# A change to a kernel

A Trainium2 kernel in Tile for eight cores. Each change is traced through the code before it is run; then its result is given, and at the end why.

## The inputs

From the reference program:

~~~python
D_MODEL = 1024
BATCH = 1
SEQ = 256
DEPTH = 2
HEAD_DIM = 64
MIX_WIDTH = D_MODEL
DIFF_WIDTH = MIX_WIDTH // 2
MOBA_WIDTH = MIX_WIDTH - DIFF_WIDTH
DIFF_HEADS = DIFF_WIDTH // (2 * HEAD_DIM)
DIFF_V_DIM = 2 * HEAD_DIM
MOBA_HEADS = MOBA_WIDTH // HEAD_DIM
PROJ_WIDTH = 3 * DIFF_WIDTH + 3 * MOBA_WIDTH
N_BIAS_HEADS = DIFF_HEADS + MOBA_HEADS
D_FF = ((8 * D_MODEL // 3 + 127) // 128) * 128
CONV_WIDTH = 3
DIFF_Q_BLOCK = 128
MOBA_BLOCK = 256
MOBA_TOPK = 3
MOBA_Q_CHUNK = 64
REL_BUCKETS = 32
REL_MAX_EXACT = REL_BUCKETS // 2
REL_MAX_DISTANCE = 1024
NORM_EPS = 1e-6
kernel_name = "hymba_diffattn_moba_convffn_trunk"
_drawn_inputs = setup_float32
def setup_float32(seed: int = 0) -> dict:
    key = jax.random.key(0)
    ks = jax.random.split(key, 14)
    f32 = jnp.float32
    nrm = lambda k, s: jax.random.normal(k, s, f32)
    resid = (2 * DEPTH) ** -0.5
    return {
        'x': nrm(ks[0], (BATCH, SEQ, D_MODEL)),
        'ln_attn_g': 1.0 + 0.02 * nrm(ks[1], (DEPTH, D_MODEL)),
        'w_in': nrm(ks[2], (DEPTH, D_MODEL, PROJ_WIDTH)) * D_MODEL ** -0.5,
        'qk_norm_g': 1.0 + 0.02 * nrm(ks[3], (DEPTH, 4, HEAD_DIM)),
        'diff_lambda': 0.1 * nrm(ks[4], (DEPTH, 4, HEAD_DIM)),
        'diff_subln_g': 1.0 + 0.02 * nrm(ks[5], (DEPTH, DIFF_V_DIM)),
        'w_out': nrm(ks[6], (DEPTH, MIX_WIDTH, D_MODEL)) * MIX_WIDTH ** -0.5 * resid,
        'ln_ffn_g': 1.0 + 0.02 * nrm(ks[7], (DEPTH, D_MODEL)),
        'w_up': nrm(ks[8], (DEPTH, D_MODEL, 2 * D_FF)) * D_MODEL ** -0.5,
        'conv_w': nrm(ks[9], (DEPTH, CONV_WIDTH, 2 * D_FF)) * CONV_WIDTH ** -0.5,
        'conv_b': 0.02 * nrm(ks[10], (DEPTH, 2 * D_FF)),
        'w_down': nrm(ks[11], (DEPTH, D_FF, D_MODEL)) * D_FF ** -0.5 * resid,
        'rel_bias': 0.5 * nrm(ks[12], (REL_BUCKETS, N_BIAS_HEADS)),
    }
def setup_float32(seed=0):
    import zlib
    import numpy as np
    out = dict(_drawn_inputs(seed))
    spreads = {}
    factors = {'ln_attn_g': 4.034,
     'qk_norm_g': 5.848,
     'diff_subln_g': 7.175,
     'ln_ffn_g': 4.862,
     'conv_b': 4.899}
    for name, (base, spread) in spreads.items():
        noise = np.random.default_rng([zlib.crc32(name.encode()), seed]).standard_normal(out[name].shape)
        drawn = base * np.exp(spread * noise) if base else spread * noise
        out[name] = __import__('jax').numpy.asarray(drawn.astype(out[name].dtype))
    for name, factor in factors.items():
        out[name] = (out[name] * factor).astype(out[name].dtype)
    return out
def setup_inputs():
    return {k: jnp.asarray(v).astype(jnp.bfloat16) for k, v in setup_float32(0).items()}
~~~

## The kernel

This version passes the check below.

~~~python
import math
import numpy as np
import ml_dtypes
import concourse.bass as bass
import concourse.tile as tile
from concourse import mybir
BF = mybir.dt.bfloat16
FP = mybir.dt.float16
F32 = mybir.dt.float32
AF = mybir.ActivationFunctionType
OP = mybir.AluOpType
AX = mybir.AxisListType
EPS = 1e-6
NEG = -1.0e30
MT = [(0, 128), (128, 128), (256, 96)]
def input_shard_spec():
    c8 = ("core_a", "core_b", "hbm")
    return {"w_out": (None, None, c8), "w_down": (None, c8, None)}
def _bucket(n):
    n = np.maximum(n, 0)
    nf = np.maximum(n, 16).astype(np.float32)
    large = 16 + (np.log(nf / np.float32(16)) / np.float32(math.log(1024 / 16)) * np.float32(16)).astype(np.int32)
    large = np.minimum(large, 31)
    return np.where(n < 16, n, large)
def _consts():
    c = np.zeros((128, 640), np.float32)
    c[:, 0:128] = np.eye(128)
    c[0:64, 128:192] = 1.0 / 64
    c[64:128, 192:256] = 1.0 / 64
    c[:, 256:384] = 1.0 / 1024
    c[:, 384:512] = 1.0 / 128
    c[:, 512:640] = np.fliplr(np.eye(128))
    e = np.zeros((33, 384), np.float32)
    for j in range(384):
        dist = 255 - j
        if dist >= 0:
            e[int(_bucket(np.array([dist]))[0]), j] = 1.0
        else:
            e[32, j] = NEG
    f = np.zeros((2, 128, 264), np.float32)
    f[0, :, 0:256] = 1.0
    f[1, :, 0:64] = 1.0
    f[1, :, 192:256] = 1.0
    f[0, :, 256], f[0, :, 257], f[0, :, 258] = 1.0, -0.5, 0.0
    f[1, :, 256], f[1, :, 257], f[1, :, 258] = 0.0, 0.0, 1.0
    return c.astype(ml_dtypes.bfloat16), e.astype(ml_dtypes.bfloat16), f.astype(ml_dtypes.bfloat16)
def kernel(tc, ins, outs):
    nc = tc.nc
    x_in, w_in, w_out, w_up, w_down = ins["x"], ins["w_in"], ins["w_out"], ins["w_up"], ins["w_down"]
    out = outs[0]
    V, A, T, G = nc.vector, nc.scalar, nc.tensor, nc.gpsimd
    np_c, np_e, np_f = _consts()
    c_dram = nc.inline_tensor(np_c, "consts_a")
    e_dram = nc.inline_tensor(np_e, "consts_e")
    f_dram = nc.inline_tensor(np_f, "consts_f")
    pid = nc.sync.partition_id()
    c4 = pid % 4
    g4 = pid // 4
    cbase = c4 * 128 + g4 * 1536
    apid = nc.scalar.partition_id()
    ac4, ag4 = apid % 4, apid // 4
    gpid = nc.gpsimd.partition_id()
    gg4 = gpid // 4
    scr = nc.dram_tensor("bias_scr", [2, 384], BF)
    LAM0 = [0.8 - 0.6 * math.exp(-0.3 * i) for i in range(2)]
    with tc.sbuf_pool(name="sb", bufs=1) as P, tc.psum_pool(name="ps", bufs=7) as PS, tc.psum_pool(name="pw", bufs=1) as PW, tc.sbuf_pool(name="wk", bufs=2) as W:
        A.preload_act_table_set("natural_log_exp_and_others")
        def ps(shape, dtype=F32):
            return PS.tile(shape, dtype, name="ps", tag="ps")
        def wt(shape, dtype, name):
            return W.tile(shape, dtype, name=name, tag=name)
        def bc(ap, axis, n):
            shp = list(ap.shape)
            if axis == 1:
                return ap.rearrange("p (o t) -> p o t", o=1).to_broadcast([shp[0], n, shp[1]])
            return ap.rearrange("p (t o) -> p t o", o=1).to_broadcast([shp[0], shp[1], n])
        D, DA, DG = nc.sync.dma_start, nc.scalar.dma_start, nc.gpsimd.dma_start
        xtok = P.tile([128, 2, 1024], BF, name="xtok")
        xsl = P.tile([128, 2, 128], BF, name="xsl")
        win = [P.tile([128, 3, 8, 128], BF, name=f"win{l}") for l in range(2)]
        wo = [P.tile([128, 8, 128], BF, name=f"wo{l}") for l in range(2)]
        wup = [P.tile([128, 8, 2, 352], BF, name=f"wup{l}") for l in range(2)]
        wdn = [P.tile([128, 3, 1024], BF, name=f"wdn{l}") for l in range(2)]
        cst = P.tile([128, 640], BF, name="cst")
        fcs = P.tile([128, 264], BF, name="fcs")
        rows = P.tile([8, 128], BF, name="rows")
        rowg = P.tile([16, 128], BF, name="rowg")
        rows2 = P.tile([6, 128], BF, name="rows2")
        lamr = P.tile([128, 2, 4, 64], BF, name="lamr")
        esel = P.tile([33, 384], BF, name="esel")
        relb = P.tile([32, 4], BF, name="relb")
        cw = P.tile([16, 352], BF, name="cw")
        cb = P.tile([128, 2, 2, 352], BF, name="cb")
        bsel = P.tile([33, 2], BF, name="bsel")
        bias = P.tile([128, 2, 256], BF, name="bias")
        ident, blk64, on1k, on128, flip = (cst[:, 128 * i:128 * i + 128] for i in range(5))
        def load_win(l, s):
            return D(out=win[l][:, s], in_=w_in[l, :, bass.ds(cbase + 512 * s, 128)].rearrange("(t p) c -> p t c", p=128))
        def load_wo(l):
            return D(out=wo[l][:], in_=w_out[l].rearrange("(t p) c -> p t c", p=128))
        def load_up(l, g, hf):
            return D(out=wup[l][:, 4 * hf:4 * hf + 4, g, :], in_=w_up[l, 512 * hf:512 * hf + 512, bass.ds(pid * 352 + 2816 * g, 352)].rearrange("(t p) c -> p t c", p=128))
        def load_dn(l, t):
            o, n = MT[t]
            return D(out=wdn[l][0:n, t, :], in_=w_down[l, o:o + n])
        V.memset(cw[:], 0.0)
        V.memset(bsel[32:33, :], 1.0)
        epsb = P.tile([128, 1], F32, name="epsb")
        V.memset(epsb[:], EPS)
        eps2 = P.tile([128, 1], F32, name="eps2")
        V.memset(eps2[:], EPS * EPS)
        epsf = P.tile([128, 128], F32, name="epsf")
        V.memset(epsf[:], EPS)
        eps8 = P.tile([128, 2, 128], BF, name="eps8")
        V.tensor_copy(eps8[:, 0, :], epsf[:])
        V.tensor_tensor(eps8[:, 1, :], epsf[:], eps8[:, 0, :], op=OP.subtract)
        one8 = P.tile([128, 128], BF, name="one8")
        V.memset(one8[:], 1.0)
        G.memset(cb[:], 0.0)
        ub = [P.tile([128, 2, 258], FP, name=f"ub{t}") for t in range(3)]
        for t in range(3):
            V.memset(ub[t][:, :, 0:2], 0.0)
        D(out=xtok[:, 0], in_=x_in[0, 0:128])
        D(out=cst[:], in_=c_dram[:, :])
        D(out=rowg[:], in_=ins["ln_attn_g"].rearrange("l (k p) -> (l k) p", p=128))
        DA(out=relb[:, 0:1], in_=ins["rel_bias"][:, bass.ds(ac4, 1)])
        DA(out=relb[:, 1:3], in_=ins["rel_bias"][:, bass.ds(ac4 * 2 + 4, 2)])
        DA(out=fcs[:], in_=f_dram[bass.ds(ag4, 1)].rearrange("o p f -> (o p) f"))
        DA(out=esel[:], in_=e_dram[:, :])
        D(out=xtok[:, 1], in_=x_in[0, 128:256])
        for s in (1, 0, 2):
            load_win(0, s)
        for d in range(2):
            DG(out=rows[:, 64 * d:64 * d + 64], in_=ins["qk_norm_g"].rearrange("l i d -> (l i) d"))
        for g in range(2):
            DG(out=cw[8 * g:8 * g + 6, :], in_=ins["conv_w"][:, :, bass.ds(gpid * 352 + 2816 * g, 352)].rearrange("l j c -> (l j) c"))
        DG(out=lamr[:], in_=ins["diff_lambda"][:, :, :].partition_broadcast(128))
        DG(out=rows2[4:6, :], in_=ins["diff_subln_g"][:, :])
        DG(out=xsl[:], in_=x_in[0, :, bass.ds(gpid * 128, 128)].rearrange("(a p) c -> p a c", p=128))
        DG(out=rows2[0:2, :], in_=ins["ln_attn_g"][:, bass.ds(gpid * 128, 128)])
        DG(out=rows2[2:4, :], in_=ins["ln_ffn_g"][:, bass.ds(gpid * 128, 128)])
        for g in range(2):
            DG(out=cb[0:1, :, g, :], in_=ins["conv_b"][:, bass.ds(gpid * 352 + 2816 * g, 352)].rearrange("(o l) c -> o l c", o=1))
        yT = [[P.tile([128, 8, 128], FP, name=f"yT{l}{a}") for a in range(2)] for l in range(2)]
        x2T = [[P.tile([128, 8, 128], BF, name=f"x2T{l}{a}") for a in range(2)] for l in range(2)]
        st2 = [[P.tile([128, 128], BF, name=f"st2{l}{a}") for a in range(2)] for l in range(2)]
        rb = [[P.tile([128, 8, 128], BF, name=f"rb{l}{a}") for a in range(2)] for l in range(2)]
        x3T = [P.tile([128, 8, 128], BF, name=f"x3T{a}") for a in range(2)]
        st3 = [P.tile([128, 128], BF, name=f"st3{a}") for a in range(2)]
        oall = [P.tile([128, 1024], BF, name=f"oall{a}") for a in range(2)]
        for t in sum(st2, []) + st3:
            G.memset(t[:], 0.0)
        stats = sum(st2, []) + st3
        shared = sum(yT, []) + sum(x2T, []) + sum(st2, []) + sum(rb, []) + x3T + st3 + oall
        idf = P.tile([128, 128], FP, name="idf")
        gA = P.tile([128, 16], F32, name="gA")
        gT = P.tile([128, 48], F32, name="gT")
        flg = P.tile([128, 8], F32, name="flg")
        fd, nh, fm = flg[:, 0:1], flg[:, 1:2], flg[:, 2:3]
        gqk = P.tile([128, 2], F32, name="gqk")
        cf = P.tile([128, 2], F32, name="cf")
        subg = P.tile([128, 2], F32, name="subg")
        dg = P.tile([128, 2, 2, 3, 3, 128], BF, name="dg")
        cwT = P.tile([128, 3, 16], F32, name="cwT")
        vmask = fcs[:, 0:256].rearrange("p (m e) -> p m e", m=2)
        kn = [P.tile([128, 256], FP, name=f"kn{l}") for l in range(2)]
        vm = [P.tile([128, 2, 2, 128], FP, name=f"vm{l}") for l in range(2)]
        xg0 = [P.tile([128, 8, 128], FP, name=f"xg0{a}") for a in range(2)]
        gate_on = {}
        def hold(name, ins_):
            gate_on[name] = ins_.ins
        def after(dma, name):
            tc.add_manual_dep(dma.ins, gate_on[name].name, mybir.DependencyInfo(mybir.DependencyClass.Sync, mybir.DependencyReason.DATA), reason="load pacing")
        with tc.collective(replica_groups=[list(range(8))], shared_outs=[t[0:8] if t in stats else t[:] for t in shared], sems=len(shared)) as cc, tc.manual_schedule(engines={mybir.EngineType.PE, mybir.EngineType.Activation, mybir.EngineType.DVE, mybir.EngineType.Pool, mybir.EngineType.SP}):
            sems = list(cc.sems)
            def exchange(dst, src, pattern, rearr=False):
                s = sems.pop(0)
                if rearr:
                    n = cc.remote_dma_broadcast_einops(dst, src, remote_sem=s, rearrange=pattern)
                else:
                    n = cc.remote_dma_broadcast_einops(dst, src, remote_sem=s, repeat=pattern)
                cc.wait_inc(s, n, acquire=[dst])
            def warm(n):
                for _ in range(n):
                    pw = PW.tile([128, 512], F32, name="pw", tag="pw")
                    T.matmul(pw[:], lhsT=ident, rhs=cst[:, 0:512], start=True, stop=True)
            def setup_bias():
                V.tensor_copy(idf[:], ident)
                tr = ps([128, 16], BF)
                T.transpose(tr[:], rowg[:], ident[0:16, 0:16])
                V.tensor_copy(gA[:], tr[:])
                V.tensor_copy(flg[:], fcs[:, 256:264])
                bt = P.tile([32, 2], F32, name="bt")
                V.tensor_scalar(bt[:], relb[:, 1:3], flg[0:32, 2:3], None, op0=OP.mult)
                for i in range(2):
                    V.scalar_tensor_tensor(bsel[0:32, i:i + 1], relb[:, 0:1], flg[0:32, 0:1], bt[:, i:i + 1], op0=OP.mult, op1=OP.add)
                bv = ps([2, 384])
                T.matmul(bv[:], lhsT=bsel[:], rhs=esel[:], start=True, stop=True)
                bvs = P.tile([2, 384], BF, name="bvs")
                V.tensor_copy(bvs[:], bv[:])
                D(out=scr[:, :], in_=bvs[:])
                s_ap = scr[:, :]
                D(out=bias[:], in_=bass.AP(s_ap.tensor, s_ap.offset, [[1, 128], [384, 2], [1, 256]]))
            def setup_qk():
                trb = ps([128, 8], BF)
                T.transpose(trb[:], rows[:], ident[0:8, 0:8])
                V.tensor_copy(gT[:, 0:8], trb[:])
                yield 0.2
                gg = P.tile([128, 4], F32, name="gg")
                for i in range(4):
                    V.scalar_tensor_tensor(gg[:, i:i + 1], gT[:, 2 * i:2 * i + 1], 0.125, gT[:, 2 * i + 1:2 * i + 2], op0=OP.mult, op1=OP.mult)
                for l in range(2):
                    V.tensor_scalar(gg[:, 2 * l + 1:2 * l + 2], gg[:, 2 * l + 1:2 * l + 2], fm, None, op0=OP.mult)
                    V.scalar_tensor_tensor(gqk[:, l:l + 1], gg[:, 2 * l:2 * l + 1], fd, gg[:, 2 * l + 1:2 * l + 2], op0=OP.mult, op1=OP.add)
            def setup_lam():
                lp = P.tile([128, 2, 2, 64], F32, name="lp")
                V.tensor_tensor(lp[:], lamr[:, :, 0::2, :], lamr[:, :, 1::2, :], op=OP.mult)
                yield 0.4
                ls = P.tile([128, 4], F32, name="ls")
                V.tensor_reduce(ls[:], lp[:].rearrange("p l i d -> p (l i) d"), axis=AX.X, op=OP.add)
                yield 0.4
                le = P.tile([128, 4], F32, name="le")
                A.activation(le[:], ls[:], AF.Exp)
                yield 0.3
                for l in range(2):
                    V.scalar_tensor_tensor(cf[:, l:l + 1], le[:, 2 * l + 1:2 * l + 2], -LAM0[l], le[:, 2 * l:2 * l + 1], op0=OP.add, op1=OP.subtract)
                    V.scalar_tensor_tensor(cf[:, l:l + 1], cf[:, l:l + 1], fd, fm, op0=OP.mult, op1=OP.add)
            def setup_out():
                trb = ps([128, 6], BF)
                T.transpose(trb[:], rows2[:], ident[0:6, 0:6])
                V.tensor_copy(gT[:, 32:38], trb[:])
                yield 0.2
                for l in range(2):
                    V.tensor_scalar(subg[:, l:l + 1], gT[:, 36 + l:37 + l], 1.0 - LAM0[l], None, op0=OP.mult)
                    V.scalar_tensor_tensor(subg[:, l:l + 1], subg[:, l:l + 1], fd, fm, op0=OP.mult, op1=OP.add)
            def setup_conv():
                for t, (o, n) in enumerate(MT):
                    tr2 = ps([128, 16], BF)
                    T.transpose(tr2[0:n, :], cw[:, o:o + n], ident[0:16, 0:16])
                    V.tensor_copy(cwT[0:n, t, :], tr2[0:n, :])
            def conv_diag(l, t):
                o, n = MT[t]
                for g in range(2):
                    for j in range(3):
                        c = 8 * g + 3 * l + j
                        V.tensor_scalar(dg[0:n, l, g, t, j, 0:n], ident[0:n, 0:n], cwT[0:n, t, c:c + 1], None, op0=OP.mult)
                    yield 0.4
            def norm_in(a):
                htok = wt([128, 1024], FP, f"htok{a}")
                ssq = wt([128, 1], F32, f"ssq{a}")
                A.activation(htok[:], xtok[:, a, :], AF.Square, accum_out=ssq[:])
                lnx = wt([128, 1], F32, f"lnx{a}")
                A.activation(lnx[:], ssq[:], AF.Ln, scale=1.0 / 1024, bias=epsb[:])
                rx = wt([128, 1], F32, f"rx{a}")
                A.activation(rx[:], lnx[:], AF.Exp, scale=-0.5)
                yield 1.8
                V.tensor_scalar(htok[:], xtok[:, a, :], rx[:], None, op0=OP.mult)
                yield 0.4
                for hf in range(2):
                    tp = ps([128, 4, 128], FP)
                    for k in range(4):
                        T.transpose(tp[:, k, :], htok[:, (4 * hf + k) * 128:(4 * hf + k + 1) * 128], idf[:])
                    V.tensor_tensor(xg0[a][:, 4 * hf:4 * hf + 4, :], tp[:], bc(gA[:, 4 * hf:4 * hf + 4], 2, 128), op=OP.mult)
                    yield 0.6
            def attn(l, a):
                nk = a + 1
                tok = slice(128 * a, 128 * a + 128)
                wi = win[l]
                xT = xg0[a] if l == 0 else x3T[a]
                pkq = ps([128, 2, 128])
                for i, s in enumerate((1, 0)):
                    for k in range(8):
                        mm = T.matmul(pkq[:, i, :], lhsT=wi[:, s, k, :], rhs=xT[:, k, :], start=k == 0, stop=k == 7)
                        if i == 0 and k == 0:
                            hold(f"attn{l}{a}", mm)
                yield 0.9
                ksq = wt([128, 2, 128], FP if l == 0 else BF, f"ksq{l}{a}")
                A.activation(ksq[:], pkq[:], AF.Square)
                pv = ps([128, 128])
                for k in range(8):
                    T.matmul(pv[:], lhsT=xT[:, k, :], rhs=wi[:, 2, k, :], start=k == 0, stop=k == 7)
                yield 0.5
                pn_ = ps([128, 2, 128])
                if l:
                    mt = ps([128, 1])
                    mm = T.matmul(mt[:], lhsT=st3[a][:], rhs=one8[:, 0:1], start=True, stop=True)
                    hold(f"stat3{a}", mm)
                    for i in range(2):
                        T.matmul(pn_[:], lhsT=eps8[:, i, :], rhs=bc(st3[a][:], 1, 2), start=i == 0, stop=False)
                T.matmul(pn_[:], lhsT=blk64, rhs=ksq[:], start=l == 0, stop=True)
                if l == 0:
                    V.tensor_tensor(vm[l][:, a], bc(pv[:], 1, 2), vmask, op=OP.mult)
                yield 0.3
                rkq = wt([128, 2, 128], F32, f"rkq{a}")
                A.activation(rkq[:], pn_[:], AF.Ln, bias=(eps2 if l else epsb)[:])
                if l:
                    rt = wt([128, 2], F32, f"rt{a}")
                    A.activation(rt[:, 0:1], mt[:], AF.Ln, bias=epsb[:])
                yield 0.6
                A.activation(rkq[:], rkq[:], AF.Exp, scale=-0.5)
                if l:
                    A.activation(rt[:, 1:2], rt[:, 0:1], AF.Exp, scale=-0.5)
                yield 0.55
                V.tensor_tensor(kn[l][:, tok], pkq[:, 0, :], rkq[:, 0, :], op=OP.mult)
                qn = wt([128, 128], FP, f"qn{a}")
                V.scalar_tensor_tensor(qn[:], pkq[:, 1, :], gqk[:, l:l + 1], rkq[:, 1, :], op0=OP.mult, op1=OP.mult)
                scs = []
                for m in range(2):
                    sc = ps([128, 128 * nk])
                    T.matmul(sc[:], lhsT=flip, rhs=bias[:, m, 128 * (1 - a):256], start=True, stop=False)
                    scs.append(sc)
                yield 0.6
                for m in range(2):
                    T.matmul(scs[m][:], lhsT=qn[64 * m:64 * m + 64, :], rhs=kn[l][64 * m:64 * m + 64, 0:128 * nk], start=False, stop=True)
                yield 0.25
                if l:
                    V.scalar_tensor_tensor(vm[l][:, a], bc(pv[:], 1, 2), rt[:, 1:2], vmask, op0=OP.mult, op1=OP.mult)
                pes, sms = [], []
                for m in range(2):
                    nmx = wt([128, 1], F32, f"nmx{m}{a}")
                    V.tensor_reduce(nmx[:], scs[m][:], axis=AX.X, op=OP.max, negate=True)
                    yield 0.3
                    pe = wt([128, 128 * nk], FP, f"pe{m}{a}")
                    sm = wt([128, 1], F32, f"sm{m}{a}")
                    A.activation(pe[:], scs[m][:], AF.Exp, bias=nmx[:], accum_out=sm[:])
                    pes.append(pe)
                    sms.append(sm)
                yield 0.35
                pts = []
                for m in range(2):
                    rec = wt([128, 1], F32, f"rec{m}{a}")
                    V.reciprocal(rec[:], sms[m][:])
                    pn = wt([128, 128 * nk], FP, f"pn{m}{a}")
                    if m == 0:
                        V.tensor_scalar(pn[:], pes[m][:], rec[:], None, op0=OP.mult)
                    else:
                        V.tensor_scalar(pn[:], pes[m][:], rec[:], cf[:, l:l + 1], op0=OP.mult, op1=OP.mult)
                    yield 0.25
                    tp = ps([128, nk, 128], FP)
                    for kt in range(nk):
                        T.transpose(tp[:, kt, :], pn[:, kt * 128:(kt + 1) * 128], idf[:])
                    pt = wt([128, nk, 128], FP, f"pt{m}{a}")
                    pts.append((pt, tp))
                for m in range(2):
                    yield 0.2
                    if m == 0:
                        V.tensor_copy(pts[m][0][:], pts[m][1][:])
                    else:
                        A.copy(pts[m][0][:], pts[m][1][:])
                yield 0.3
                py = ps([128, 128])
                for m in range(2):
                    for kt in range(nk):
                        T.matmul(py[:], lhsT=vm[l][:, kt, m, :], rhs=pts[m][0][:, kt, :], start=m + kt == 0, stop=m == 1 and kt == nk - 1)
                yield 0.3
                ysq = wt([128, 128], BF, f"ysq{a}")
                A.activation(ysq[:], py[:], AF.Square)
                yield 0.35
                pyn = ps([128, 128])
                T.matmul(pyn[:], lhsT=on128, rhs=ysq[:], start=True, stop=True)
                yield 0.2
                ry = wt([128, 128], F32, f"ry{a}")
                A.activation(ry[:], pyn[:], AF.Ln, bias=epsb[:])
                yield 0.35
                A.activation(ry[:], ry[:], AF.Exp, scale=nh)
                yield 0.4
                ys = wt([128, 128], FP, f"ys{a}")
                V.scalar_tensor_tensor(ys[:], py[:], subg[:, l:l + 1], ry[:], op0=OP.mult, op1=OP.mult)
                yield 0.3
                exchange(yT[l][a][:], ys[:], "R p f -> S p R f")
                yield 1.7
            resid = {}
            def send_x(px, gcol, xdst, sdst, key):
                xs = wt([128, 128], BF, f"xs{key[-1]}")
                V.tensor_scalar(xs[:], px[:], gT[:, gcol:gcol + 1], None, op0=OP.mult)
                sq = wt([128, 128], BF, f"sq{key[-1]}")
                A.activation(sq[:], px[:], AF.Square)
                yield 0.3
                exchange(xdst, xs[:], "R p f -> S p R f")
                pst = ps([1, 128])
                T.matmul(pst[:], lhsT=on1k[:, 0:1], rhs=sq[:], start=True, stop=True)
                yield 0.2
                srow = wt([1, 128], BF, f"srow{key[-1]}")
                V.tensor_copy(srow[:], pst[:])
                yield 0.25
                exchange(sdst, srow[:], "R p f -> S (R p) f")
                hi = P.tile([128, 128], BF, name=f"hi{key}")
                lo = P.tile([128, 128], BF, name=f"lo{key}")
                A.copy(hi[:], px[:])
                yield 0.4
                V.tensor_tensor(lo[:], px[:], hi[:], op=OP.subtract)
                resid[key] = (hi, lo)
            def proj(l, a):
                px = ps([128, 128])
                if l == 0:
                    T.matmul(px[:], lhsT=xsl[:, a, :], rhs=ident, start=True, stop=False)
                else:
                    for i in range(2):
                        T.matmul(px[:], lhsT=ident, rhs=resid[f"m{a}"][i][:], start=i == 0, stop=False)
                for h in range(8):
                    mm = T.matmul(px[:], lhsT=wo[l][:, h, :], rhs=yT[l][a][:, h, :], start=False, stop=h == 7)
                    if h == 0:
                        hold(f"proj{l}{a}", mm)
                yield 0.55
                yield from send_x(px, 34 + l, x2T[l][a][:], st2[l][a][0:8], f"p{l}{a}")
                yield 0.9
            def ffn(l, a):
                xT = x2T[l][a]
                act = wt([128, 3, 128], BF, f"act{a}")
                lo = 2 + 128 * a
                pus, pcs = [], []
                rr = wt([128, 128], F32, f"rr{a}")
                def silu(t):
                    n = MT[t][1]
                    pc = pcs[t]
                    ee = wt([128, 128], F32, f"ee{a}")
                    A.activation(ee[0:n], pc[0:n, 0, :], AF.Exp, scale=-1.0)
                    yield 0.35
                    e1 = wt([128, 128], F32, f"e1{a}")
                    V.tensor_scalar(e1[0:n], ee[0:n], 1.0e18, 1.0, op0=OP.min, op1=OP.add)
                    yield 0.2
                    A.activation(ee[0:n], e1[0:n], AF.Ln)
                    yield 0.35
                    A.activation(e1[0:n], ee[0:n], AF.Exp, scale=-1.0)
                    yield 0.35
                    ag = wt([128, 128], F32, f"ag{a}")
                    V.tensor_tensor(ag[0:n], pc[0:n, 0, :], e1[0:n], op=OP.mult)
                    V.tensor_tensor(act[0:n, t, :], pc[0:n, 1, :], ag[0:n], op=OP.mult)
                def conv(t):
                    o, n = MT[t]
                    V.tensor_tensor(ub[t][0:n, :, lo:lo + 128], pus[t][0:n], bc(rr[0:n], 1, 2), op=OP.mult)
                    yield 0.35
                    pc = ps([128, 2, 128])
                    pcs.append(pc)
                    for g in range(2):
                        T.matmul(pc[0:n, g, :], lhsT=cb[:, l, g, o:o + n], rhs=one8[:], start=True, stop=False)
                        for j in range(3):
                            T.matmul(pc[0:n, g, :], lhsT=dg[0:n, l, g, t, j, 0:n], rhs=ub[t][0:n, g, 128 * a + j:128 * a + j + 128], start=False, stop=j == 2)
                def up(t):
                    o, n = MT[t]
                    pu = ps([128, 2, 128])
                    pus.append(pu)
                    for g in range(2):
                        for k in range(8):
                            mm = T.matmul(pu[0:n, g, :], lhsT=wup[l][:, k, g, o:o + n], rhs=xT[:, k, :], start=k == 0, stop=k == 7)
                            if t == 0 and g == 0 and k == 0:
                                hold(f"ffn{l}{a}", mm)
                up(0)
                yield 0.4
                pst = ps([128, 128])
                mm = T.matmul(pst[:], lhsT=one8[:], rhs=st2[l][a][:], start=True, stop=True)
                hold(f"stat2{l}{a}", mm)
                yield 0.5
                A.activation(rr[:], pst[:], AF.Ln, bias=epsb[:])
                yield 0.4
                up(1)
                A.activation(rr[:], rr[:], AF.Exp, scale=-0.5)
                yield 0.35
                yield from conv(0)
                up(2)
                yield 0.5
                yield from conv(1)
                yield 0.1
                yield from silu(0)
                yield from conv(2)
                yield from silu(1)
                yield from silu(2)
                yield 0.35
                part = wt([128, 8, 128], BF, f"part{a}")
                for i in range(4):
                    pd = ps([128, 2, 128])
                    for m in range(2):
                        mm = 2 * i + m
                        for t, (o, n) in enumerate(MT):
                            T.matmul(pd[:, m, :], lhsT=wdn[l][0:n, t, mm * 128:(mm + 1) * 128], rhs=act[0:n, t, :], start=t == 0, stop=t == 2)
                    yield 0.35
                    if i % 2 == 0:
                        A.copy(part[:, 2 * i:2 * i + 2, :], pd[:])
                    else:
                        V.tensor_copy(part[:, 2 * i:2 * i + 2, :], pd[:])
                yield 0.4
                exchange(rb[l][a][:], part[:], "R p S f -> S p R f", rearr=True)
                yield 1.7
            def merge(l, a):
                hi, lo = resid[f"p{l}{a}"]
                pr = ps([128, 128])
                if l == 0:
                    T.matmul(pr[:], lhsT=ident, rhs=hi[:], start=True, stop=False)
                    T.matmul(pr[:], lhsT=ident, rhs=lo[:], start=False, stop=False)
                    for r in range(8):
                        mm = T.matmul(pr[:], lhsT=ident, rhs=rb[l][a][:, r, :], start=False, stop=r == 7)
                        if r == 0:
                            hold(f"merge{l}{a}", mm)
                    yield 0.55
                    yield from send_x(pr, 33, x3T[a][:], st3[a][0:8], f"m{a}")
                    yield 0.9
                else:
                    T.matmul(pr[:], lhsT=hi[:], rhs=ident, start=True, stop=False)
                    T.matmul(pr[:], lhsT=lo[:], rhs=ident, start=False, stop=False)
                    for r in range(8):
                        T.matmul(pr[:], lhsT=rb[l][a][:, r, :], rhs=ident, start=False, stop=r == 7)
                    yield 0.55
                    os_ = wt([128, 128], BF, f"os{a}")
                    V.tensor_copy(os_[:], pr[:])
                    yield 0.3
                    exchange(oall[a][:], os_[:], "R p f -> S p (R f)")
                    yield 1.7
                    D(out=out[0, 128 * a:128 * a + 128, :], in_=oall[a][:])
                    yield 0.1
            def stream(a):
                for l in range(2):
                    yield from attn(l, a)
                    yield from proj(l, a)
                    yield from ffn(l, a)
                    if l == 0 and a == 1:
                        pass
                    yield from merge(l, a)
            def need(name):
                while name not in gate_on:
                    yield 0.3
            def setup():
                yield from setup_qk()
                yield 0.3
                setup_conv()
                yield 0.2
                yield from conv_diag(0, 0)
                yield from setup_lam()
                yield from conv_diag(0, 1)
                yield from conv_diag(0, 2)
                yield from setup_out()
                yield 2.0
                for t in range(3):
                    yield from conv_diag(1, t)
            def loads():
                load_wo(0)
                for hf in range(2):
                    for g in range(2):
                        load_up(0, g, hf)
                for t in range(3):
                    load_dn(0, t)
                yield from need("stat201")
                for s in (1, 0, 2):
                    after(load_win(1, s), "stat201")
                after(load_wo(1), "stat201")
                yield from need("stat31")
                for hf in range(2):
                    for g in range(2):
                        after(load_up(1, g, hf), "stat31")
                yield from need("stat211")
                for t in range(3):
                    after(load_dn(1, t), "stat211")
            def run(*streams):
                clock = [[t0, i, s] for i, (t0, s) in enumerate(streams)]
                while clock:
                    c = min(clock)
                    try:
                        c[0] += next(c[2])
                    except StopIteration:
                        clock.remove(c)
            setup_bias()
            T_SETUP, T_LOADS, T_B = 3.0, 6.0, 5.0
            def head_stream(a):
                yield from norm_in(a)
                yield from stream(a)
            run((0.0, head_stream(0)), (T_B, head_stream(1)), (T_SETUP, setup()), (T_LOADS, loads()))
~~~

## The check

Each version is built for the chip and then run in the instruction-level simulator with its race detector on. The run must end, and the outputs must be finite and agree with the reference within bounds. A version can fail by a data race, a semaphore race, a deadlock, NaN or inf, wrong values, a read of memory that it has not written, or a refusal by the build. The simulator fills memory that was never written with NaN and refuses most reads of bytes that still belong to an earlier tile. Tile gives a tile its slot at its first write; tiles of one tag take their slots in the order in which the code first writes them, while other ready work may be reordered; a deadlock over slots is found when the kernel is built. The race detector takes semaphore waits and drains, with what follows from them, as order. Queue order serves between TensorE's matmuls and transposes, except in the row-tile case below; on another engine it does not order a compute instruction's write after an earlier compute instruction's read, whatever the distance. It also counts as data races, when nothing orders them, two engines on one PSUM bank and 32-partition quadrant, reads included; two matmuls from different row tiles of one tiling mode into one bank and quadrant; and two Pool instructions in which different Q7 cores both read or both write the same 16 partitions, the cores being counted from each operand's start partition. A wait on an engine's compute instruction covers its earlier compute instructions. Most reads of SBUF or PSUM bytes last written under another tensor's name are refused, padding included.

## Change 1, to the kernel above

~~~diff
--- before.py
+++ after.py
@@ -558,7 +558,7 @@
                     except StopIteration:
                         clock.remove(c)
             setup_bias()
-            T_SETUP, T_LOADS, T_B = 3.0, 6.0, 5.0
+            T_SETUP, T_LOADS, T_B = 3.0, 6.0, 9.0
             def head_stream(a):
                 yield from norm_in(a)
                 yield from stream(a)
~~~

### Trace

1. The diff has one hunk: `T_B` goes from 5.0 to 9.0. It is the start clock of `head_stream(1)` in `run`. No shape, pool, tag, bank or semaphore count is edited. What moves is the order in which the generators emit code: everything of half a=1 comes 4.0 later relative to half 0, `setup()` and `loads()`.

2. `run` picks `min(clock)` and adds the yielded amount. The yields do not depend on `a`, so stream 1 trails stream 0 by exactly 9.0. Durations: `norm_in` gives 1.8+0.4+0.6+0.6 = 3.4. `attn` sums to 9.45 (7.75 up to the exchange, then 1.7). `proj` is 0.55+1.15+0.9 = 2.6. `ffn` is 1.65 before conv(0), 7.4 before the first down matmul, 10.9 in all. `merge` at l=0 is 2.6. A layer is therefore 25.55.

3. Does the longer lag break `ub[t]`, which both layers share? Half 1 reads columns 128 and 129, written by half 0. Half 0 overwrites them in layer 1, 25.55 after its layer 0 write, while half 1 reads 9.0 after it. 9.0 < 25.55, so the read falls in between. `kn[l]` and `vm[l]` are per layer and written by half 0 first. That suspicion closes.

4. Setup products: `gqk`, `cf`, `subg` and `dg` are needed first by stream 0, and neither stream 0 nor `setup()` moved. Stream 1 reads them later than before. Closed.

5. The loads stream depends on stream 1 through `need`. First gate: `yield from need("stat201")`. The name is `f"stat2{l}{a}"` with l=0, a=1, set in `ffn(0,1)` after `up(0)` and `yield 0.4`. Its clock is 9.0+3.4+9.45+2.6+0.4 = 24.85; polling every 0.3 finds it by about 25.15. Then `load_win(1, s)` and `load_wo(1)` are emitted. Their first reader is `attn(1,0)` at 3.4+25.55 = 28.95. The writes precede the reads.

6. Second gate: `need("stat31")`, the `f"stat3{a}"` hold in `attn(1,1)`, after yields 0.9 and 0.5. Clock: 9.0+3.4+25.55+1.4 = 39.35, seen by about 39.65. The four `load_up(1, g, hf)` follow. First reader is `up(0)` of `ffn(1,0)` at 28.95+9.45+2.6 = 41.0. The margin is about 1.35, so this still holds.

7. Third gate: `need("stat211")`, l=1, a=1, set in `ffn(1,1)`. Clock: 9.0+28.95+12.05+0.4 = 50.4, seen no earlier than that. Only then does `after(load_dn(1, t), "stat211")` emit the DMAs into `wdn[1]`. Is any reader earlier? `ffn(1,0)` starts at 41.0. Its yields up to the down loop: 0.4, 0.5, 0.4, 0.35 (1.65); conv(0) 0.35 (2.0); 0.5 (2.5); conv(1) 0.35 (2.85); 0.1 (2.95); silu(0) 1.25 (4.2); conv(2) 0.35 (4.55); silu(1) (5.8); silu(2) (7.05); 0.35 (7.4). So `T.matmul(pd[:, m, :], lhsT=wdn[l][0:n, t, mm * 128:...], ...)` with l=1 is emitted at 48.4.

8. The remaining trips: i=0 at 48.4, i=1 at 48.75, i=2 at 49.1, i=3 at 49.45. All 24 matmuls of half 0 precede 50.4. At lag 5.0 the gate was at 46.4, seen by about 46.7, before 48.4; the margin of about 1.7 is less than the 4.0 of the shift.

9. Does any other line write `wdn[1]` first? `wdn` comes from `P.tile` without a memset; the only writer is `load_dn`. `load_dn(0, t)` fills `wdn[0]`, a separate tile. Dependencies follow emission order, so the load can only be ordered after these reads. Nothing supplies data to the matmuls: `wdn[1]` has neither a write nor, by the first-write rule, a slot at that point.

10. PSUM: the seven `ps` slots see a different overlap of the two halves. Tiles such as `pkq`, `scs` and `pu` live across yields, so a slot cycle is conceivable, but no such cycle was established here. It would be only a possible fault beside a certain one.

11. Weighing: step 7 is certain by the clock arithmetic and independent of hardware timing. The forecast is a read of the never-written `wdn[1]` by the layer 1 down projection of half 0. If nothing stopped that read, NaN would follow; a refusal by the builder is the other way it could appear.

Verdict before the run: it reads memory that it has not written, or goes out of bounds (chance of passing: 4 in 100).

### Result

The version read memory that it had not written, or went out of bounds.

~~~text
concourse.bass_interp.WorkerFailure: Worker process crashed during simulation: 2 (exit code 1), 3 (exit code 1), 4 (exit code 1), 5 (exit code 1), 6 (exit code 1), 7 (exit code 1), 8 (exit code 1)
Worker 2 raised RuntimeError: Attempt to read data for sbuf tensor wdn1_122 (id: 15) accessed memory that's uninitialized
(The other workers' errors are in this exception's `raised`, and on stderr.)
~~~

## Trying a fix

Steps 7 and 8 found this fault: worker 2's `wdn1_122` is `wdn[1]`, read at 48.4 to 49.45 while `load_dn(1, t)` waits for `stat211` at 50.4. The load needs a gate in the half that reads first: `stat210`, 7.0 before that read whatever `T_B` is.

~~~diff
--- before.py
+++ after.py
@@ -547,7 +547,7 @@
                     for g in range(2):
                         after(load_up(1, g, hf), "stat31")
-                yield from need("stat211")
+                yield from need("stat210")
                 for t in range(3):
-                    after(load_dn(1, t), "stat211")
+                    after(load_dn(1, t), "stat210")
             def run(*streams):
                 clock = [[t0, i, s] for i, (t0, s) in enumerate(streams)]
~~~

`stat210` is set at 41.4 and polled by about 41.7, before the first read at 48.4. Its matmul follows the `stat31` matmul that paces the loads queued ahead, so no cyclic wait is seen. The other gates keep margins of about 4.0 and 1.4. The longer lag might expose a PSUM slot cycle, but `attn` holds at most four `ps` tiles across yields and `ffn` three, which fit in seven. A pass is likely. Chance of passing: 92 in 100.

The patched version passed the check.

The run confirms that the earlier gate closes the fault, on no chip. It cures it, keeps `T_B = 9.0`, and gives up pacing `load_dn(1, t)` behind `ffn(1,1)`. "7.0 before that read whatever `T_B` is" holds only for the setting of `stat210`: the load also sits behind `need("stat31")`, set at `T_B` + 30.35. That gate, with `stat201`, is the other place to mend if the lag grows.

## Why change 1 failed

The rule that decides it is that Tile takes dependencies from the access history, in emission order. A load emitted after its readers can only be ordered behind them. With `T_B = 5.0` the late gate stood at 46.4, which protected the down projection of half 0.

A chip would be harmed too, by the code: the projection would multiply by whatever bytes lay there. Not run.

The trace in hindsight. Step 7 decided it, with step 8 placing all four trips of the down loop before the gate and step 9 showing no other writer of `wdn[1]`. Recounted sums agree: `attn` 9.45, `ffn` 10.9, layer 25.55, gates 24.85, 39.35 and 50.4.

Two clauses slip without touching the verdict. Step 1 says that half 1 moves 4.0 against `loads()`; that holds only for the ungated loads, since the gated ones wait for half 1 and move with it, as step 5 then says. Step 3 puts half 1's read 9.0 after half 0's write; `conv` yields 0.35 between its write of `ub[t]` and its matmuls, so the read comes 9.35 after, still below 25.55.

The result settles step 11's doubt over where the read surfaces: the build finished and the simulator refused it. Step 10's slot cycle, left open there, did not stop the build of the failing version, and the patched version, with the same lag, passed, so it has no such deadlock.

To carry over. When a start offset or yield shifts one generator against another, compute for each gated load the clock at which its gate is set and the clock of the first reader of the loaded tile, above all where the gate is set by one stream and the other stream reads first. Count the gates queued ahead of it in the same generator too.
